# A change to a kernel

A Trainium2 kernel in raw Bass. Each change is traced through the code before it is run; then its result is given, and at the end why.

## The inputs

From the reference program:

~~~python
D_MODEL = 2048
BATCH = 1
SEQ = 256
DEPTH = 1
CHUNK = 64
Q_BLOCK = 128
MIX_WIDTH = D_MODEL
DIFF_HEADS = 4
DIFF_QK_DIM = 128
DIFF_V_DIM = 2 * DIFF_QK_DIM
DIFF_WIDTH = DIFF_HEADS * DIFF_V_DIM
GMLP_CHUNK = 128
GMLP_GROUPS = 8
GMLP_GROUP_DIM = 128
GMLP_WIDTH = GMLP_GROUPS * GMLP_GROUP_DIM
IN_DIM = 3 * DIFF_HEADS * 2 * DIFF_QK_DIM // 2 * 2 // 2 * 1 + 0
IN_DIM = 2 * (DIFF_HEADS * 2 * DIFF_QK_DIM) + DIFF_WIDTH + 2 * GMLP_WIDTH
NUM_BUCKETS = 32
MAX_DISTANCE = 128
FFN_HIDDEN = ((8 * D_MODEL // 3 + 255) // 256) * 256
PLE_DIM = 256
EPS = 1e-6
NEG_INF = -1e30
N_META = 16
POOL_WIDTH = D_MODEL
POOL_WINDOWS = (2, 4, 8, 16)
N_POOL_GROUPS = len(POOL_WINDOWS)
POOL_GROUP = POOL_WIDTH // N_POOL_GROUPS
CONV_WIDTH = D_MODEL
CONV_K = 3
N_BRANCHES = 2
FFN_HIDDEN_2 = ((8 * D_MODEL // 3 + 255) // 256) * 256
IN_PROJ_WIDTH = POOL_WIDTH + 3 * CONV_WIDTH + N_BRANCHES * D_MODEL
_drawn_inputs = setup_inputs
def setup_inputs(seed=0):
    out = dict(first_inputs(seed))
    for name, value in second_inputs(seed + 1).items():
        if name != "x":
            out[name + "_2"] = value
    return out
def setup_inputs(seed=0):
    import zlib
    import numpy as np
    out = dict(_drawn_inputs(seed))
    spreads = {}
    factors = {'lambda_k1': 2.957,
     'lambda_q2': 2.884,
     'gmlp_ln_b': 7.168,
     'norm_mix_g_2': 2.977,
     'b_gate_2': 8.0,
     'pool_scale_2': 30.933,
     'norm_ffn_g_2': 14.984,
     'norm_final_g_2': 7.719}
    for name, (base, spread) in spreads.items():
        noise = np.random.default_rng([zlib.crc32(name.encode()), seed]).standard_normal(out[name].shape)
        drawn = base * np.exp(spread * noise) if base else spread * noise
        out[name] = __import__('jax').numpy.asarray(drawn.astype(out[name].dtype))
    for name, factor in factors.items():
        out[name] = (out[name] * factor).astype(out[name].dtype)
    return out
~~~

## The kernel

This version passes the check below. Parts that the changes do not touch are left out, as marked.

~~~python
import math
from contextlib import ExitStack
import numpy as np
import concourse.bass as bass
from concourse import mybir
ALU = mybir.AluOpType
ACT = mybir.ActivationFunctionType
AXX = mybir.AxisListType.X
F32 = mybir.dt.float32
F32R = mybir.dt.float32r
P = 128
D = 2048
T = 256
META = 16
TM = META + T
KT = D // P
GC = 512
MT = GC // P
HID = 5632
HEADS = 4
CHUNK = 64
EPS = 1e-6
QSCALE = 128 ** -0.5
LAM_INIT = 0.8 - 0.6 * math.exp(-0.3 * 0)
NEG = -1e30
LINE = 512
WINDOWS = (2, 4, 8, 16)
WIDEST_FIRST = (3, 2, 1, 0)
VT0 = META - 2
BROW = 576
TOKEN_AT = META + 16
TV = TM - VT0
LO_META = TM + T
RAWS = 4
RING = 4
AHEAD = 3
DVE_COLS = ((0, 640), (640, 1280))
ACT_COLS = ((1280, 1664), (1664, 2048))
V1 = {"attn": 0, "ffn": 16, "fin": 32, "mix2": 48, "ffn2": 64, "subln": 80, "ln_g": 82, "ln_b": 90}
V2 = {"bgate": 0, "pscale": 32, "conv": 48}
V1N, V1K, V2N = 98, 82, 96
X_BANK = (2, 3, 4, 5, 6, 7, 2, 3)
BAND = P + T
class Segment:
    def __init__(self, name, turns, kinds, pieces, reads, loads, peel=0):
        self.name, self.turns, self.kinds, self.pieces = name, turns, kinds, pieces
        self.reads = reads
        self.loads = loads
        self.peel = peel
        self.per_turn = pieces * len(kinds)
def schedule():
    s = []
    def add(*a, **k):
        s.append(Segment(*a, **k))
    def pair(w, col, row=0):
        return [(w, row, col, 2 * GC), (w, row, col + GC, 2 * GC)]
# ... lines 57 to 83 left out
def ffn(add, name, n, gate, up, down, kinds, layout):
    src = n - 4
    for c, groups in enumerate((4, 4, 3)):
        first = 4 * GC * c
        add(f"{name}_up{c}", groups, ["gate", "up"], 8, ("A", "halves", src),
            [(gate[0], 0, gate[1] + first, GC), (up[0], 0, up[1] + first, GC)], peel=0 if c else 1)
        add(f"{name}_down{c}", 2, [kinds[c]] * 2, 2 * groups, ("B", layout, n),
            [(down, first, 0, 2 * GC), (down, first, GC, 2 * GC)], peel=2 if c == 2 else 0)
        n += groups
    return n + 4 if kinds[2] == "res_gate" else n
PER = {
# ... lines 95 to 99 left out
MORE = {"res_ffn": 2, "res_ffn2": 2, "part": 1, "res_gate": 1, "gate": 1, "up": 1, "plgate": 3, "ga": 2, "gbr": 1,
        "cg": 1, "cb": 1, "cout": 1, "u2": 2, "cv": 0}
SIDE = {
# ... lines 103 to 114 left out
    for _step, _at in (("scores", 0), ("turn", 4), ("pv", 6), ("head_norm", 7), ("turn_out", 10)):
        _n = 1 + 6 * _head + _at
        SIDE.setdefault(("g", _n) if _n < 16 else ("u", _n - 16), []).append((_step, _head))
for _step, _at in (("norm_stats", 0), ("norm_root", 1), ("norm_scale", 2)):
    SIDE.setdefault(("u", _at), []).insert(0, _step)
SIDE.setdefault(("u", 14), []).append("gate_mix0")
EVERY_TURN = {("f2_up1", 0): (0, 248), ("f2_up2", 0): (0, 248), ("conv", 16): (0, P), ("conv", 40): (0, P)}
FIRST_TURN = {("f1_up0", 8): (0, P), ("f1_up0", 9): (1, P), ("f1_up0", 10): (2, P), ("pool", 0): (0, P), ("pool", 1): (1, P),
              ("f2_up0", 8): (0, P), ("conv", 17): (1, P), ("conv", 41): (1, P)}
def steps_of(seg, at, t):
    first = FIRST_TURN.get((seg.name, at)) if t == 0 else None
    return first or EVERY_TURN.get((seg.name, at))
class Tally:
    def __init__(self, sem):
        self.sem, self.n, self.turn, self.per = sem, 0, None, 0
    def mark(self, ins):
        ins.then_inc(self.sem, 1)
        self.n += 1
    def skip(self, k=1):
        self.n += k
    def now(self):
        return self.n if self.turn is None else self.turn * self.per + self.n
def turns_of(eng, seg, tallies, run, lead=0):
# ... lines 138 to 154 left out
def bass_two_blocks(nc, ins, out):
    SEGS, TOTAL = schedule()
    with ExitStack() as ctx:
        def sem(name):
            return ctx.enter_context(nc.semaphore(name))
        def sb(name, shape, dt=F32):
            return ctx.enter_context(nc.sbuf_tensor(name, shape, dt))
        def overlay(**shapes):
            with ExitStack() as own:
                return [own.enter_context(nc.sbuf_tensor(n, s[0], s[1])) if isinstance(s, tuple) else
                        own.enter_context(nc.sbuf_tensor(n, s, F32)) for n, s in shapes.items()]
        raw = sb("raw", [P, RAWS, 4, GC])
        hi = sb("hi", [P, RING, 2, GC], F32R)
        lo = sb("lo", [P, RING, 2, GC], F32R)
        rstd_meta = sb("rstd_meta", [P, META])
        tiny = sb("tiny", [P, 2, TM])
        A = sb("A", [P, KT, 2 * T], F32R)
# ... lines 172 to 176 left out
        B = sb("B", [P, KT, BROW], F32R)
# ... lines 178 to 180 left out
        ident = sb("ident", [P, P])
# ... lines 182 to 187 left out
        metaT = sb("metaT", [P, KT, META])
        p_in = sb("p_in", [P, 2, T])
        V, U, Gt, bias, wsT, bs_row, probs, probsT = overlay(
            V=[P, 2, 1024], U=[P, 8, T], Gt=[P, 2, 1024], bias=[P, HEADS, T], wsT=[P, 8, P], bs_row=[P, 8, P],
            probs=[P, 2, 3 * P], probsT=[P, 3 * P])
        o_head = work[:, 0:2, :]
        _, relb_in, meta_in, vin1, vin2, relb, onehot, lamv, rb = overlay(
            v_skip=[P, 2048 - 8], relb_in=[32, HEADS], meta_in=[META, D], vin1=[V1N, P], vin2=[V2N, P], relb=[32, HEADS, 32],
            onehot=[32, LINE], lamv=[P, 4, P], rb=[P, 2, P])
        _, ws_in = overlay(ws_skip=[P, 2 * 1024 + 2048 + 2048 + 1024 + 1024 + 1024], ws_in=[P, 8, P])
        silu_s, UP, _, PT = overlay(silu_s=[P, MT, T], UP=[P, KT, T], pad_pt=[P, 32], PT=([P, 2, 2 * T], F32R))
# ... lines 199 to 203 left out
        ps = ctx.enter_context(nc.psum_tensor("ps", [P, 8, 512], F32))
        skew = nc.dram_tensor("skewed_lines", [HEADS, P, LINE + 1], F32, kind="Internal").ap()
        raw_landed = [sem(f"raw_landed{i}") for i in range(RAWS)]
        hi_ready, lo_ready, pieces_used = sem("hi_ready"), sem("lo_ready"), sem("pieces_used")
        psum_free = sem("psum_free")
        act_ready = sem("act_ready")
        v_step, s_step = sem("v_step"), sem("s_step")
        to_act, to_dve = sem("to_act"), sem("to_dve")
        v_to_pe, s_to_pe, pe_done = sem("v_to_pe"), sem("s_to_pe"), sem("pe_done")
        consts_set, gain_landed, early_landed = sem("consts_set"), sem("attn_gain_landed"), sem("early_landed")
        gmlp_normed = sem("gmlp_normed")
        left_scaled = sem("left_scaled")
        half_done = sem("first_token_half_done")
        x_landed = [sem(f"x_landed{i}") for i in range(4)]
        x_kept = sem("x_kept")
        skew_written, bias_landed, late_landed, stored = (
            sem("skew_written"), sem("bias_landed"), sem("late_landed"), sem("stored"))
        NEARLY = 19
        block = ctx.enter_context(nc.Block())
        def gain(name, k):
            v, at = (vec1, V1[name]) if name in V1 else (vec2, V2[name])
            return v[:, bass.ds(k + at, 1)]
        def row_of(r, n):
            return r.unsqueeze(1).to_broadcast([P, n, r.shape[1]])
        def some(buf, k, n, a, b):
            return buf[:, bass.ds(k, n), a:b]
        def by_token(x):
            return x.rearrange("p k t -> p t k")
        R = r_row[:, META:TM]
# ... lines 233 to 240 left out
        def _(sp):
            def load_x(c):
                sp.dma_start(xtok[:, :, c * GC:(c + 1) * GC],
                             ins["x"][0].rearrange("(a p) d -> p a d", p=P)[:, :, c * GC:(c + 1) * GC]).then_inc(x_landed[c], 16)
            def small_loads():
                sp.dma_start(relb_in[:, :], ins["rel_bias"]).then_inc(early_landed, 16)
                sp.dma_start(onehot[:, :], ins["bucket_onehot"]).then_inc(early_landed, 16)
                sp.dma_start(ws_in[:, :, :], ins["gmlp_ws"][0].rearrange("g i j -> i g j")).then_inc(early_landed, 16)
                sp.dma_start(meta_in[:, :], ins["meta_tokens_2"]).then_inc(early_landed, 16)
                for j, name in enumerate(("lambda_q1", "lambda_k1", "lambda_q2", "lambda_k2")):
                    sp.dma_start(lamv[:, j, :], ins[name].to_broadcast([P, P])).then_inc(early_landed, 16)
                for name, src in (("ffn", ins["ffn_norm_g"][0]), ("fin", ins["final_norm_g"]), ("mix2", ins["norm_mix_g_2"]),
                                  ("ffn2", ins["norm_ffn_g_2"]), ("subln", ins["subln_g"][0]),
                                  ("ln_g", ins["gmlp_ln_g"][0]), ("ln_b", ins["gmlp_ln_b"][0])):
                    n = src.shape[0] // P
                    sp.dma_start(vin1[V1[name]:V1[name] + n, :], src.rearrange("(k p) -> k p", p=P)).then_inc(early_landed, 16)
                sp.dma_start(vin2[0:32, :], ins["b_gate_2"].rearrange("(k p) -> k p", p=P)).then_inc(early_landed, 16)
                sp.dma_start(vin2[32:48, :], ins["pool_scale_2"].rearrange("(k p) -> k p", p=P)).then_inc(early_landed, 16)
                sp.dma_start(vin2[48:96, :], ins["conv_w_2"].rearrange("c (k p) -> (c k) p", p=P)).then_inc(early_landed, 16)
                sp.dma_start(p_in[:, :, :], ins["p"][0, 0].rearrange("(a p) d -> p a d", p=P)).then_inc(early_landed, 16)
            def weights(name):
                w = ins[name]
                if name == "pool_w_2":
                    return w.rearrange("g (k p) n -> p (g k) n", p=P)
                return (w[0] if len(w.shape) == 3 else w).rearrange("(k p) n -> p k n", p=P)
            for seg in SEGS:
                def run(turn, t):
                    done = 0
                    for name, row, col, step in seg.loads if seg.name != "plup" else seg.loads[::2]:
                        for q in range(max(1, seg.pieces // 2)):
# ... lines 271 to 277 left out
                            if not isinstance(n, int) or n >= RAWS:
                                sp.wait_ge(lo_ready, n * 2 - 2 * RAWS + 2)
                            if seg.name == "plup":
                                src = weights(name)[:, :, col:col + 2 * GC].rearrange("p k (c n) -> p c k n", c=2)
                                for c in range(2):
                                    sp.dma_start(raw[:, slot, 2 * c:2 * c + 2, :], src[:, c]).then_inc(raw_landed[slot], 8 * 2)
                            else:
                                k = row // P + 4 * q
                                sp.dma_start(raw[:, slot, :, :], weights(name)[:, k:k + 4, bass.ds(turn * step + col, GC)]
                                             ).then_inc(raw_landed[slot], 16)
                assert seg.turns == 1 or seg.peel >= seg.turns - 1 or seg.per_turn // 2 % RAWS == 0, seg.name
                turns_of(sp, seg, {}, run)
            for a in range(2):
                for i, (c, e) in enumerate(DVE_COLS):
                    sp.wait_ge(left_scaled, 2 * a + i + 1)
                    sp.dma_start(out[0, a * P:(a + 1) * P, c:e], HT[:, a, c:e]).then_inc(stored, 16)
            sp.wait_ge(stored, 2 * 16 * (len(DVE_COLS) + len(ACT_COLS)))
        PLUP = next(s for s in SEGS if s.name == "plup")
        QK = next(s for s in SEGS if s.name == "qk")
        def landed(n):
            extra = [sum(16 for u in range(2) if (PLUP.p0 // 2 + u) % RAWS == s) for s in range(RAWS)]
            first = PLUP.p0 // 2
            slot = n % RAWS
            return 16 * (n // RAWS + 1) + (extra[slot] if n >= first else 0)
        @block.gpsimd
        def _(pool):
            pool.memset(ident[:, :], 0.0).then_inc(consts_set, 1)
            pool.memset(ones[:, :], 1.0).then_inc(consts_set, 1)
            pool.wait_ge(consts_set, 2)
            pool.affine_select(out=ident[:, :], in_=ident[:, :], compare_op=ALU.not_equal, fill=1.0,
                               base=0, pattern=[[-1, P]], channel_multiplier=1).then_inc(consts_set, 1)
        def first_tile(seg, turn, g):
            if seg.kinds == ["gate", "up"]:
                return turn * MT
            if "cv" in seg.kinds:
                return turn * 2 * MT + g // 3 * MT
            if seg.name in ("u2", "pool"):
                return WIDEST_FIRST[g] * MT
            return (turn * len(seg.kinds) + g) * MT
        def walk(eng, tallies, split, evacuate, side, last):
            at = {"split": AHEAD}
            for seg in SEGS:
                def run(turn, t):
                    base = seg.p0 + (t or 0) * seg.per_turn
                    def split_to(end):
                        while at["split"] < end:
                            n = turn * seg.per_turn + seg.p0 + at["split"]
                            if not isinstance(n, int) or n < TOTAL:
                                split(n, base + at["split"])
                            at["split"] += 1
                    for g, kind in enumerate(seg.kinds):
                        G = turn * len(seg.kinds) + seg.g0 + g
# ... lines 330 to 334 left out
                                def more():
                                    left[0] -= 1
                                    split_to(at["split"] + 1)
# ... lines 338 to 353 left out
        def _(act):
            asked, given, ready = Tally(to_act), Tally(to_dve), Tally(act_ready)
            own, pe_out, pe_in = Tally(s_step), Tally(pe_done), Tally(s_to_pe)
            def wait(tally):
                act.wait_ge(tally.sem, tally.now())
            def wait_alone(tally):
                act.wait_ge(tally.sem, tally.now())
                act.nop(nofuse=True)
            def split(n, slot):
                raw_slot = slot // 2 % RAWS
                if isinstance(n, int):
                    act.wait_ge(raw_landed[raw_slot], landed(n // 2))
                elif slot % 2 == 0 or slot < AHEAD:
                    act.wait_ge(raw_landed[raw_slot], turn_landed(n, slot))
                if not isinstance(n, int) or n >= RING:
                    act.wait_ge(pieces_used, n - RING + 1)
                act.activation(hi[:, slot % RING], raw[:, raw_slot, 2 * (slot % 2):2 * (slot % 2) + 2, :],
                               ACT.Copy).then_inc(hi_ready, 1)
            def turn_landed(n, slot):
                s = slot % (2 * RAWS)
                late = 16 * sum((PLUP.p0 // 2 + u) % RAWS == s // 2 for u in range(2)) if slot > PLUP.p0 else 0
                return (n - s) * (16 // (2 * RAWS)) + 16 + late
            def wait_group(G):
                act.wait_ge(psum_free, G + 1)
                act.nop(nofuse=True)
            def high_parts(buf, k, a, src, name, n=MT):
                for i in range(n):
                    last = act.activation(buf[:, bass.ds(k + i, 1), a:a + T], src(i), ACT.Copy, scale=gain(name, k + i))
                return last
            def residual_out(k, G):
                wait_group(G)
                given.mark(act.activation(some(A, k, 4, 0, T), some(h, k, 4, 0, T), ACT.Copy))
                ready.skip()
# ... lines 387 to 467 left out
            def log_exp_tables():
                if tables[0] != "log_exp":
                    act.preload_act_table_set("natural_log_exp_and_others")
                tables[0] = "log_exp"
            def with_function(out, x, function, **more):
                tables[0] = "other"
                return act.activation(out, x, function, **more)
            def rsqrt_start(var, mid, r):
                log_exp_tables()
                asked.skip()
                wait(asked)
                own.mark(act.activation(mid, var, ACT.Ln))
                wait(own)
                given.mark(act.activation(r, mid, ACT.Exp, scale=-0.5))
            def side(step, G, more):
# ... lines 483 to 560 left out
                elif step in ("turn_h0", "turn_h1"):
# ... lines 562 to 569 left out
                    if half:
                        act.dma_start(gfin_row[:, :], ins["norm_final_g_2"].unsqueeze(0).to_broadcast([P, D])).then_inc(late_landed, 16)
                else:
                    name, hd = step
# ... lines 574 to 604 left out
                        given.mark(last)
                        if hd % 2:
                            ready.skip()
            def high_x(u):
                pe_out.skip()
                wait(pe_out)
                given.mark(high_parts(A, 2 * u, 0, lambda i: ps[:, X_BANK[u], i * T:(i + 1) * T].unsqueeze(1), "attn", 2))
            act.dma_start(vin1[0:KT, :], ins["attn_norm_g"][0].rearrange("(k p) -> k p", p=P)).then_inc(gain_landed, 16)
            log_exp_tables()
            act.wait_ge(consts_set, 2)
            own.mark(act.activation(small[:, 57:58], ones[:, 0:1], ACT.Copy))
            pe_out.skip()
            asked.skip()
            wait(asked)
            for c in range(2):
                high_x(2 * c)
                high_x(2 * c + 1)
                ready.skip()
                if c == 0:
                    split(0, 0)
                split(c + 1, c + 1)
            def last():
                for a in range(2):
                    asked.skip()
                    wait(asked)
                    given.mark(act.activation(pb_copy[:, 2 * a:2 * a + 2, :], HT[:, a, D - GC:D].rearrange("p (a b) -> p a b", a=2),
                                              ACT.Square, accum_out=small[:, 43 + 4 * a:44 + 4 * a]))
                    act.wait_ge(to_dve, given.now())
                    own.mark(act.activation(small[:, 52 + a:53 + a], small[:, 43 + 4 * a:44 + 4 * a], ACT.Ln, scale=1.0 / D,
                                            bias=small[:, 38 + a:39 + a]))
                    wait(own)
                    given.mark(act.activation(r_tok[:, a:a + 1], small[:, 52 + a:53 + a], ACT.Exp, scale=-0.5))
                    asked.skip()
                    wait(asked)
                    for c, e in ACT_COLS:
                        own.mark(act.activation(HT[:, a, c:e], HT[:, a, c:e], ACT.Copy, scale=r_tok[:, a:a + 1]))
                    for i, (c, e) in enumerate(ACT_COLS):
                        act.wait_ge(s_step, own.now() - len(ACT_COLS) + i + 1)
                        act.dma_start(out[0, a * P:(a + 1) * P, c:e], HT[:, a, c:e]).then_inc(stored, 16)
            walk(act, {1: asked, 2: given, 3: ready}, split, evacuate, side, last)
        @block.vector
        def _(dve):
            own, asked, given, ready = Tally(v_step), Tally(to_act), Tally(to_dve), Tally(act_ready)
            pe_out, pe_in = Tally(pe_done), Tally(v_to_pe)
            def wait(tally):
                dve.wait_ge(tally.sem, tally.now())
            def step(ins):
                own.mark(ins)
                wait(own)
            def hand(ins):
                asked.mark(ins)
            def split(n, slot):
                dve.wait_ge(hi_ready, n + 1)
                if not isinstance(n, int) or n >= RING:
                    dve.wait_ge(pieces_used, n - RING + 1)
                dve.tensor_tensor(lo[:, slot % RING], raw[:, slot // 2 % RAWS, 2 * (slot % 2):2 * (slot % 2) + 2, :],
                                  hi[:, slot % RING], ALU.subtract).then_inc(lo_ready, 1)
            def sums_done(end):
                dve.wait_ge(pieces_used, end)
                wait(given)
                wait(ready)
            def free_sums(ins, G):
                ins.then_inc(psum_free, 1)
                dve.wait_ge(psum_free, G + 1)
            def low_parts(buf, k, a, src, name, n=MT):
                for i in range(n):
                    last = dve.scalar_tensor_tensor(out=buf[:, bass.ds(k + i, 1), a + T:a + 2 * T],
                                                    in0=src(i), scalar=gain(name, k + i), in1=buf[:, bass.ds(k + i, 1), a:a + T],
                                                    op0=ALU.mult, op1=ALU.subtract)
                return last
            def add_squares(src, row):
                step(dve.tensor_reduce(tiny[:, row, 0:T], by_token(src), AXX, ALU.add))
                step(dve.tensor_tensor(sumsq[:, row, :], sumsq[:, row, :], tiny[:, row, 0:T], ALU.add))
            def residual_out(k, meanwhile):
                hk = some(h, k, 4, 0, T)
                meanwhile()
                given.skip()
                wait(given)
                ready.mark(dve.tensor_tensor(some(A, k, 4, T, 2 * T), hk, some(A, k, 4, 0, T), ALU.subtract))
# ... lines 684 to 834 left out
            def times_gain(gi):
                dve.wait_ge(late_landed, 32)
                x = HT[:, :, bass.ds(gi * GC, GC)]
                dve.tensor_tensor(x, x, row_of(gfin_row[:, bass.ds(gi * GC, GC)], 2), ALU.mult)
            def finish_split(buf, k):
                given.skip()
                wait(given)
                ready.mark(dve.tensor_tensor(some(buf, k, 4, T, 2 * T), work[:, :, :], some(buf, k, 4, 0, T), ALU.subtract))
            def rsqrt(var, mid, r, src, scale, meanwhile=lambda: None):
                hand(dve.tensor_scalar(var, src, scale, EPS, ALU.mult, ALU.add))
                dve.wait_ge(to_act, asked.now())
                meanwhile()
                given.skip()
                wait(given)
                return newton(var, mid, r)
            def newton(var, mid, r):
                step(dve.tensor_tensor(mid, r, r, ALU.mult))
                step(dve.scalar_tensor_tensor(out=mid, in0=mid, scalar=-0.5, in1=var, op0=ALU.mult, op1=ALU.mult))
                return dve.scalar_tensor_tensor(out=r, in0=mid, scalar=1.5, in1=r, op0=ALU.add, op1=ALU.mult)
            def side(what, G, more):
# ... lines 855 to 867 left out
                elif what == "copy_relb":
                    dve.wait_ge(early_landed, 16 * NEARLY)
                    pe_in.mark(dve.tensor_copy(relb[:, :, :], relb_in[:, :].unsqueeze(2).to_broadcast([32, HEADS, 32])))
                elif what == "first_v":
# ... lines 872 to 887 left out
                elif what == "row_out":
                    dve.wait_ge(pe_done, pe_out.now() - 1)
                    pe_in.mark(dve.tensor_copy(R, ps[:, 3, 0:T]))
                    wait(pe_in)
                elif what == "read_bias":
                    pass
# ... lines 894 to 898 left out
                elif what == "ws_out":
# ... lines 900 to 902 left out
                    dve.tensor_copy(vec1[:, :], ps[:, 6, T:T + V1K])
                    dve.tensor_copy(ln_cols[:, :], ps[:, 6, T + V1K:T + V1N])
                    dve.tensor_copy(vec2[:, :], ps[:, 6, T + P:T + P + V2N])
                    pe_in.mark(dve.tensor_copy(metaT[:, :, :], ps[:, 6, 0:KT * META].rearrange("p (k t) -> p k t", k=KT)))
                    wait(pe_in)
                elif what == "meta_squares":
                    step(dve.tensor_tensor(tiny[:, 0, 0:KT * META], metaT[:, :, :].rearrange("p k t -> p (k t)"),
# ... lines 910 to 962 left out
                elif what in ("gate_mix0", "gate_mix1"):
                    c = int(what[-1])
                    wait(pe_in)
                    wait(given)
                    x = V8[:, 4 * c:4 * c + 4, :]
# ... lines 968 to 1014 left out
                elif what in ("turn_h0", "turn_h1"):
                    pe_out.skip()
                    if what == "turn_h1":
                        dve.wait_ge(s_to_pe, 1 + HEADS + 2)
                else:
                    name, hd = what
# ... lines 1021 to 1065 left out
                            ready.mark(last)
                        else:
                            step(last)
            def low_x(u):
                given.skip()
                wait(given)
                return low_parts(A, 2 * u, 0, lambda i: ps[:, X_BANK[u], i * T:(i + 1) * T].unsqueeze(1), "attn", 2)
# ... lines 1073 to 1075 left out
            hand(dve.tensor_copy(vec1[:, 0:KT], ps[:, 1, 0:KT]))
            dve.wait_ge(to_act, asked.now())
            pe_out.skip(4)
            for c in range(2):
                low_x(2 * c)
                ready.mark(low_x(2 * c + 1))
                if c == 0:
                    split(0, 0)
                split(c + 1, c + 1)
            def last():
                b0 = 4 * ((SEGS[-1].g0 + MT - 1) % 2)
                squares = small[:, 40:48].rearrange("p (a g) -> p a g", a=2)
                step(dve.tensor_reduce(small[:, 58:60], squares[:, :, 0:MT - 1], AXX, ALU.add))
                step(dve.tensor_scalar(small[:, 38:40], small[:, 58:60], 1.0 / D, EPS, ALU.mult, ALU.add))
                step(dve.tensor_scalar(small[:, 60:62], small[:, 38:40], -0.5, None, ALU.mult))
                for a in range(2):
                    if a == 0:
                        dve.wait_ge(half_done, 1)
                    else:
                        dve.wait_ge(pieces_used, TOTAL)
                    x = HT[:, a, D - GC:D]
                    hand(dve.tensor_tensor(x, x, ps[:, b0 + a, :], ALU.add))
                    given.skip()
                    wait(given)
                    r = r_tok[:, a:a + 1]
                    own.mark(dve.scalar_tensor_tensor(out=small[:, 36 + a:37 + a], in0=small[:, 43 + 4 * a:44 + 4 * a], scalar=-0.5 / D,
                                                      in1=small[:, 60 + a:61 + a], op0=ALU.mult, op1=ALU.add))
                    own.mark(dve.tensor_tensor(x, x, gfin_row[:, D - GC:D], ALU.mult))
                    given.skip()
                    wait(given)
                    wait(own)
                    step(dve.scalar_tensor_tensor(out=small[:, 62 + a:63 + a], in0=r, scalar=small[:, 36 + a:37 + a], in1=r,
                                                  op0=ALU.mult, op1=ALU.mult))
                    hand(dve.scalar_tensor_tensor(out=r, in0=small[:, 62 + a:63 + a], scalar=1.5, in1=r, op0=ALU.add, op1=ALU.mult))
                    dve.wait_ge(to_act, asked.now())
                    for c, e in DVE_COLS:
                        dve.tensor_scalar(HT[:, a, c:e], HT[:, a, c:e], r, None, ALU.mult).then_inc(left_scaled, 1)
            walk(dve, {0: own, 1: asked, 2: given, 3: ready}, split, evacuate, side, last)
        @block.tensor
        def _(pe):
            done, v_in, s_in = Tally(pe_done), Tally(v_to_pe), Tally(s_to_pe)
            def wait(tally):
                pe.wait_ge(tally.sem, tally.now())
            def busy(n):
                for _ in range(n):
                    pe.transpose(ps[:, 0, 0:P], ident[:, :], ident[:, :])
            def turn_x(u):
                for i in range(2):
                    for a in range(2):
                        k = 2 * u + i
                        last = pe.transpose(ps[:, X_BANK[u], i * T + a * P:i * T + (a + 1) * P], xtok[:, a, k * P:(k + 1) * P], ident[:, :])
                done.mark(last)
            pe.wait_ge(consts_set, 3)
            busy(12)
            pe.wait_ge(gain_landed, 16)
            done.mark(pe.transpose(ps[:, 1, 0:KT], vin1[0:KT, :], ident[0:KT, 0:KT]))
            for c in range(2):
                pe.wait_ge(x_landed[c], 16)
                turn_x(2 * c)
                turn_x(2 * c + 1)
                if c == 0:
                    busy(12)
            def high(slot, kk, m):
                return hi[:, slot % RING, kk, m * P:(m + 1) * P]
            def low(slot, kk, m):
                return lo[:, slot % RING, kk, m * P:(m + 1) * P]
            def activations(buf, layout):
                return {"A": A, "B": {"halves": B_halves, "token": B_token}.get(layout, B), "PT": PT}[buf]
            def two_passes(seg, g):
                layout = seg.reads[1]
                return layout in ("halves", "wide_halves") or (layout == "conv" and seg.kinds[g] == "cb")
            def highs(seg, g, j, slot, b0, n, steps):
                buf, layout, _ = seg.reads
                X = activations(buf, layout)
                at = 0 if layout == "halves" else META
                pe.wait_ge(hi_ready, n + 1)
                for kk in range(2):
                    k = 2 * j + kk + (4 * WIDEST_FIRST[g] if seg.name == "pool" else 0)
                    for part in range(2):
                        x = X[:, k, at + part * T:at + (part + 1) * T]
                        for m in range(MT):
                            if steps and kk == 0 and part == 1 and m == steps[0]:
                                for a, b in ((0, steps[1]), (steps[1], T)):
                                    pe.matmul(ps[:, b0 + m, a:b], high(slot, kk, m), x[:, a:b], start=False, stop=False)
                            else:
                                pe.matmul(ps[:, b0 + m, 0:T], high(slot, kk, m), x, start=j == 0 and kk == 0 and part == 0, stop=False)
            def lows(seg, g, j, slot, b0, n):
                buf, layout, _ = seg.reads
                X = activations(buf, layout)
                pe.wait_ge(lo_ready, n + 1)
                for kk in range(2):
                    k = 2 * j + kk + (4 * WIDEST_FIRST[g] if seg.name == "pool" else 0)
                    Xh = X[:, k, 0:T] if layout == "halves" else X[:, k, META:TM]
                    for m in range(MT):
                        last = pe.matmul(ps[:, b0 + m, 0:T], low(slot, kk, m), Xh, start=False,
                                         stop=j == seg.pieces - 1 and kk == 1)
                last.then_inc(pieces_used, 1)
            def piece(seg, g, j, slot, b0, n):
                buf, layout, _ = seg.reads
                X = activations(buf, layout)
                pe.wait_ge(lo_ready, n + 1)
                for kk in range(2):
                    k = 2 * j + kk + (4 * WIDEST_FIRST[g] if seg.name == "pool" else 0)
                    first = j == 0 and kk == 0
                    final = j == seg.pieces - 1 and kk == 1
                    if layout == "token":
                        for a in range(2):
                            Xh, Xl = X[:, k, a * P:(a + 1) * P], X[:, k, T + a * P:T + (a + 1) * P]
                            to = ps[:, b0 + a, :]
                            pe.matmul(to, Xh, hi[:, slot % RING, kk, :], start=first, stop=False)
                            pe.matmul(to, Xh, lo[:, slot % RING, kk, :], start=False, stop=False)
                            last = pe.matmul(to, Xl, hi[:, slot % RING, kk, :], start=False, stop=final)
                        continue
                    for m in range(MT):
                        Wh, Wl = high(slot, kk, m), low(slot, kk, m)
                        Xh, Xl = X[:, k, 0:T], X[:, k, T:2 * T]
                        to = ps[:, b0 + m // 2, (m % 2) * T:(m % 2 + 1) * T]
                        pe.matmul(to, Wh, Xh, start=first and m % 2 == 0, stop=False, skip_group_check=True)
                        pe.matmul(to, Wh, Xl, start=False, stop=False, skip_group_check=True)
                        last = pe.matmul(to, Wl, Xh, start=False, stop=final, skip_group_check=True)
                last.then_inc(pieces_used, 1)
            def with_meta(seg, g, j, slot, b0, n):
                ahead = META if seg.reads[1] == "wide" else META - VT0
                first, final = j == 0, j == seg.pieces - 1
                pe.wait_ge(hi_ready, n + 1)
                for kk in range(2):
                    for m in range(MT):
                        pe.matmul(ps[:, b0 + m, 0:ahead + T], high(slot, kk, m), B[:, 2 * j + kk, META - ahead:TM],
                                  start=first and kk == 0, stop=False, skip_group_check=True)
                for kk in range(2):
                    for m in range(MT):
                        pe.matmul(ps[:, b0 + m, ahead:ahead + T + ahead], high(slot, kk, m), B[:, 2 * j + kk, TM:TM + T + ahead],
                                  start=False, stop=False, skip_group_check=True)
                pe.wait_ge(lo_ready, n + 1)
                for kk in range(2):
                    for m in range(MT):
                        last = pe.matmul(ps[:, b0 + m, 0:ahead + T], low(slot, kk, m), B[:, 2 * j + kk, META - ahead:TM],
                                         start=False, stop=final and kk == 1, skip_group_check=True)
                last.then_inc(pieces_used, 1)
            def side(seg, what, G):
# ... lines 1216 to 1222 left out
                elif what in ("turn_x2", "turn_x3"):
                    c = int(what[-1])
                    pe.wait_ge(x_landed[c], 16)
                    if c == 3:
                        pe.wait_ge(x_kept, 1)
# ... lines 1228 to 1237 left out
                elif what == "turn_ws":
                    wait(v_in)
                    pe.transpose(ps[:, 6, T:T + V1N], vin1[:, :], ident[0:V1N, 0:V1N])
                    pe.transpose(ps[:, 6, T + P:T + P + V2N], vin2[:, :], ident[0:V2N, 0:V2N])
                    for g in range(8):
                        pe.transpose(ps[:, 2 + g // 4, (g % 4) * P:(g % 4 + 1) * P], ws_in[:, g, :], ident[:, :])
                    for k in range(KT):
                        last = pe.transpose(ps[:, 6, k * META:(k + 1) * META], meta_in[:, k * P:(k + 1) * P], ident[0:META, 0:META])
                    done.mark(last)
                elif what == "first_ffn_rstd":
                    b = 4 * ((G + 1) % 2)
                    pe.wait_ge(act_ready, seg.reads[2] + 4)
                    pe.wait_ge(psum_free, G)
                    pe.matmul(ps[:, b, 0:META], ones[:, :], rstd_meta[:, :], start=True, stop=True)
# ... lines 1252 to 1282 left out
                elif what in ("ffn_rstd", "double_rstd"):
                    b = 4 * ((G + 1) % 2)
                    pe.wait_ge(act_ready, seg.reads[2] + 4)
                    pe.wait_ge(psum_free, G)
                    for i in range(1 if what == "ffn_rstd" else 2):
# ... lines 1288 to 1331 left out
            def last_pieces(seg, b0):
                first = seg.pieces - RING
                for a in range(2):
                    for j in range(first, seg.pieces):
                        n = TOTAL - seg.pieces + j
                        if a == 0:
                            pe.wait_ge(lo_ready, n + 1)
                        for kk in range(2):
                            k = 2 * j + kk
# ... lines 1341 to 1349 left out
            for seg in SEGS:
                def run(turn, t):
                    for g, kind in enumerate(seg.kinds):
                        G = turn * len(seg.kinds) + seg.g0 + g
# ... lines 1354 to 1362 left out
                        for j in range(seg.pieces - RING if at_end else seg.pieces):
                            n = turn * seg.per_turn + seg.p0 + g * seg.pieces + j
                            slot = seg.p0 + g * seg.pieces + j + (t or 0) * seg.per_turn
                            chunk = g if seg.name == "pool" else j // 2
                            if seg.name == "pool" and j == 0 or seg.name not in ("pool", "plup") and g == 0 and j % 2 == 0:
                                pe.wait_ge(act_ready, seg.reads[2] + chunk + 1)
                            beside = SIDE.get((seg.name, g * seg.pieces + j), ()) if t == 0 else ()
                            if seg.reads[1] == "wide" or seg.reads[1] == "conv" and not two_passes(seg, g):
                                with_meta(seg, g, j, slot, b0, n)
                            elif not two_passes(seg, g):
                                piece(seg, g, j, slot, b0, n)
                            else:
                                highs(seg, g, j, slot, b0, n, steps_of(seg, g * seg.pieces + j, t))
                                lows(seg, g, j, slot, b0, n)
# ... lines 1377 to 1381 left out
def bucket_onehot():
    rel = np.arange(LINE) - (T - 1)
    n = np.abs(rel)
    large = 8 + (np.log(np.maximum(n, 1).astype(np.float32) / np.float32(8)) / np.float32(math.log(16)) * np.float32(8)).astype(np.int32)
    bucket = np.where(rel > 0, 16, 0) + np.where(n < 8, n, np.minimum(large, 15))
    return (bucket[None, :] == np.arange(32)[:, None]).astype(np.float32)
_INS = ["x", "p", "w_in", "w_out", "attn_norm_g", "ffn_norm_g", "final_norm_g", "lambda_q1", "lambda_k1", "lambda_q2",
# ... lines 1389 to 1391 left out
def kernel(**inputs):
# ... lines 1393 to 1395 left out
    arrays, ins = {}, {}
    for name in _INS + ["bucket_onehot"]:
        a = np.ascontiguousarray(inputs[name]) if name in inputs else bucket_onehot()
        arrays[f"in_{name}_dram"] = a
        ins[name] = nc.dram_tensor(f"in_{name}_dram", a.shape, mybir.dt.from_np(a.dtype), kind="ExternalInput").ap()
    out = nc.dram_tensor("out_dram", (1, T, D), F32, kind="ExternalOutput").ap()
# ... lines 1402 to 1405 left out
~~~

## The check

Each version is built for the chip and then run in the instruction-level simulator with its race detector on. The run must end, and the outputs must be finite and agree with the reference within bounds. A version can fail by a data race, a semaphore race, a deadlock, NaN or inf, wrong values, a read of memory that it has not written, or a refusal by the build. The simulator fills memory that was never written with NaN and refuses most reads of bytes that still belong to an earlier tile. The race detector takes semaphore waits and drains, with what follows from them, as order. Queue order serves between TensorE's matmuls and transposes, except in the row-tile case below; on another engine it does not order a compute instruction's write after an earlier compute instruction's read, whatever the distance. It also counts as data races, when nothing orders them, two engines on one PSUM bank and 32-partition quadrant, reads included; two matmuls from different row tiles of one tiling mode into one bank and quadrant; and two Pool instructions in which different Q7 cores both read or both write the same 16 partitions, the cores being counted from each operand's start partition. A wait on an engine's compute instruction covers its earlier compute instructions. Most reads of SBUF or PSUM bytes last written under another tensor's name are refused, padding included.

## Change 1, to the kernel above

~~~diff
--- before.py
+++ after.py
@@ -115,11 +115,13 @@
     for _step, _at in (("scores", 0), ("turn", 4), ("pv", 6), ("head_norm", 7), ("turn_out", 10)):
         _n = 1 + 6 * _head + _at
         SIDE.setdefault(("g", _n) if _n < 16 else ("u", _n - 16), []).append((_step, _head))
-for _step, _at in (("norm_stats", 0), ("norm_root", 1), ("norm_scale", 2)):
+for _step, _at in (("norm_stats", 0), ("norm_scale", 2)):
     SIDE.setdefault(("u", _at), []).insert(0, _step)
+SIDE.setdefault(("u", 1), []).append("norm_root")
 SIDE.setdefault(("u", 14), []).append("gate_mix0")
 EVERY_TURN = {("f2_up1", 0): (0, 248), ("f2_up2", 0): (0, 248), ("conv", 16): (0, P), ("conv", 40): (0, P)}
 FIRST_TURN = {("f1_up0", 8): (0, P), ("f1_up0", 9): (1, P), ("f1_up0", 10): (2, P), ("pool", 0): (0, P), ("pool", 1): (1, P),
+              ("u", 2): (0, P), ("u", 4): (0, P), ("u", 8): (0, P), ("u", 11): (0, P),
               ("f2_up0", 8): (0, P), ("conv", 17): (1, P), ("conv", 41): (1, P)}
 def steps_of(seg, at, t):
     first = FIRST_TURN.get((seg.name, at)) if t == 0 else None
@@ -192,7 +194,7 @@
             probs=[P, 2, 3 * P], probsT=[P, 3 * P])
         o_head = work[:, 0:2, :]
         _, relb_in, meta_in, vin1, vin2, relb, onehot, lamv, rb = overlay(
-            v_skip=[P, 2048 - 8], relb_in=[32, HEADS], meta_in=[META, D], vin1=[V1N, P], vin2=[V2N, P], relb=[32, HEADS, 32],
+            v_skip=[P, 2048 - 8], relb_in=[32, HEADS], meta_in=[P, 2 * P], vin1=[V1N, P], vin2=[V2N, P], relb=[32, HEADS, 32],
             onehot=[32, LINE], lamv=[P, 4, P], rb=[P, 2, P])
         _, ws_in = overlay(ws_skip=[P, 2 * 1024 + 2048 + 2048 + 1024 + 1024 + 1024], ws_in=[P, 8, P])
         silu_s, UP, _, PT = overlay(silu_s=[P, MT, T], UP=[P, KT, T], pad_pt=[P, 32], PT=([P, 2, 2 * T], F32R))
@@ -216,9 +218,10 @@
         half_done = sem("first_token_half_done")
         x_landed = [sem(f"x_landed{i}") for i in range(4)]
         x_kept = sem("x_kept")
+        first_raw, first_hi, first_lo = sem("first_raw_piece_landed"), sem("first_half_piece_hi"), sem("first_half_piece_lo")
         skew_written, bias_landed, late_landed, stored = (
             sem("skew_written"), sem("bias_landed"), sem("late_landed"), sem("stored"))
-        NEARLY = 19
+        NEARLY = 26
         block = ctx.enter_context(nc.Block())
         def gain(name, k):
             v, at = (vec1, V1[name]) if name in V1 else (vec2, V2[name])
@@ -246,7 +249,9 @@
                 sp.dma_start(relb_in[:, :], ins["rel_bias"]).then_inc(early_landed, 16)
                 sp.dma_start(onehot[:, :], ins["bucket_onehot"]).then_inc(early_landed, 16)
                 sp.dma_start(ws_in[:, :, :], ins["gmlp_ws"][0].rearrange("g i j -> i g j")).then_inc(early_landed, 16)
-                sp.dma_start(meta_in[:, :], ins["meta_tokens_2"]).then_inc(early_landed, 16)
+                for c in range(8):
+                    sp.dma_start(meta_in[c * META:(c + 1) * META, :],
+                                 ins["meta_tokens_2"][:, 2 * c * P:2 * (c + 1) * P]).then_inc(early_landed, 16)
                 for j, name in enumerate(("lambda_q1", "lambda_k1", "lambda_q2", "lambda_k2")):
                     sp.dma_start(lamv[:, j, :], ins[name].to_broadcast([P, P])).then_inc(early_landed, 16)
                 for name, src in (("ffn", ins["ffn_norm_g"][0]), ("fin", ins["final_norm_g"]), ("mix2", ins["norm_mix_g_2"]),
@@ -281,6 +286,10 @@
                                 src = weights(name)[:, :, col:col + 2 * GC].rearrange("p k (c n) -> p c k n", c=2)
                                 for c in range(2):
                                     sp.dma_start(raw[:, slot, 2 * c:2 * c + 2, :], src[:, c]).then_inc(raw_landed[slot], 8 * 2)
+                            elif isinstance(n, int) and n == 0:
+                                src = weights(name)[:, 0:4, col:col + GC]
+                                sp.dma_start(raw[:, 0, 0:2, :], src[:, 0:2]).then_inc(first_raw, 16)
+                                sp.dma_start(raw[:, 0, 2:4, :], src[:, 2:4]).then_inc(raw_landed[0], 16)
                             else:
                                 k = row // P + 4 * q
                                 sp.dma_start(raw[:, slot, :, :], weights(name)[:, k:k + 4, bass.ds(turn * step + col, GC)]
@@ -605,6 +614,13 @@
                         given.mark(last)
                         if hd % 2:
                             ready.skip()
+            def first_piece():
+                pe_out.skip()
+                wait(pe_out)
+                act.wait_ge(first_raw, 16)
+                for kk in range(2):
+                    given.mark(high_parts(A, kk, 0, lambda i: ps[:, X_BANK[0], kk * T:(kk + 1) * T].unsqueeze(1), "attn", 1))
+                    act.activation(hi[:, 0, kk, :], raw[:, 0, kk, :], ACT.Copy).then_inc(hi_ready if kk else first_hi, 1)
             def high_x(u):
                 pe_out.skip()
                 wait(pe_out)
@@ -616,13 +632,14 @@
             pe_out.skip()
             asked.skip()
             wait(asked)
-            for c in range(2):
-                high_x(2 * c)
-                high_x(2 * c + 1)
-                ready.skip()
-                if c == 0:
-                    split(0, 0)
-                split(c + 1, c + 1)
+            first_piece()
+            high_x(1)
+            ready.skip()
+            split(1, 1)
+            high_x(2)
+            high_x(3)
+            ready.skip()
+            split(2, 2)
             def last():
                 for a in range(2):
                     asked.skip()
@@ -903,7 +920,8 @@
                     dve.tensor_copy(vec1[:, :], ps[:, 6, T:T + V1K])
                     dve.tensor_copy(ln_cols[:, :], ps[:, 6, T + V1K:T + V1N])
                     dve.tensor_copy(vec2[:, :], ps[:, 6, T + P:T + P + V2N])
-                    pe_in.mark(dve.tensor_copy(metaT[:, :, :], ps[:, 6, 0:KT * META].rearrange("p (k t) -> p k t", k=KT)))
+                    pe_in.mark(dve.tensor_copy(metaT[:, :, :].rearrange("p (c i) t -> p c i t", i=2),
+                                                 ps[:, 6, 0:KT * META].rearrange("p (i c t) -> p c i t", i=2, c=8)))
                     wait(pe_in)
                 elif what == "meta_squares":
                     step(dve.tensor_tensor(tiny[:, 0, 0:KT * META], metaT[:, :, :].rearrange("p k t -> p (k t)"),
@@ -1066,6 +1084,13 @@
                             ready.mark(last)
                         else:
                             step(last)
+            def first_piece():
+                for kk in range(2):
+                    given.skip()
+                    wait(given)
+                    low_parts(A, kk, 0, lambda i: ps[:, X_BANK[0], kk * T:(kk + 1) * T].unsqueeze(1), "attn", 1)
+                    dve.wait_ge(hi_ready if kk else first_hi, 1)
+                    dve.tensor_tensor(lo[:, 0, kk, :], raw[:, 0, kk, :], hi[:, 0, kk, :], ALU.subtract).then_inc(lo_ready if kk else first_lo, 1)
             def low_x(u):
                 given.skip()
                 wait(given)
@@ -1076,12 +1101,12 @@
             hand(dve.tensor_copy(vec1[:, 0:KT], ps[:, 1, 0:KT]))
             dve.wait_ge(to_act, asked.now())
             pe_out.skip(4)
-            for c in range(2):
-                low_x(2 * c)
-                ready.mark(low_x(2 * c + 1))
-                if c == 0:
-                    split(0, 0)
-                split(c + 1, c + 1)
+            first_piece()
+            ready.mark(low_x(1))
+            split(1, 1)
+            low_x(2)
+            ready.mark(low_x(3))
+            split(2, 2)
             def last():
                 b0 = 4 * ((SEGS[-1].g0 + MT - 1) % 2)
                 squares = small[:, 40:48].rearrange("p (a g) -> p a g", a=2)
@@ -1126,15 +1151,13 @@
                         last = pe.transpose(ps[:, X_BANK[u], i * T + a * P:i * T + (a + 1) * P], xtok[:, a, k * P:(k + 1) * P], ident[:, :])
                 done.mark(last)
             pe.wait_ge(consts_set, 3)
-            busy(12)
+            busy(16)
             pe.wait_ge(gain_landed, 16)
             done.mark(pe.transpose(ps[:, 1, 0:KT], vin1[0:KT, :], ident[0:KT, 0:KT]))
-            for c in range(2):
-                pe.wait_ge(x_landed[c], 16)
-                turn_x(2 * c)
-                turn_x(2 * c + 1)
-                if c == 0:
-                    busy(12)
+            pe.wait_ge(x_landed[0], 16)
+            turn_x(0)
+            turn_x(1)
+            busy(16)
             def high(slot, kk, m):
                 return hi[:, slot % RING, kk, m * P:(m + 1) * P]
             def low(slot, kk, m):
@@ -1170,15 +1193,23 @@
                         last = pe.matmul(ps[:, b0 + m, 0:T], low(slot, kk, m), Xh, start=False,
                                          stop=j == seg.pieces - 1 and kk == 1)
                 last.then_inc(pieces_used, 1)
-            def piece(seg, g, j, slot, b0, n):
+            def piece(seg, g, j, slot, b0, n, steps=None):
                 buf, layout, _ = seg.reads
                 X = activations(buf, layout)
-                pe.wait_ge(lo_ready, n + 1)
+                if isinstance(n, int) and n == 0:
+                    pe.wait_ge(first_lo, 1)
+                else:
+                    pe.wait_ge(lo_ready, n + 1)
                 for kk in range(2):
                     k = 2 * j + kk + (4 * WIDEST_FIRST[g] if seg.name == "pool" else 0)
                     first = j == 0 and kk == 0
                     final = j == seg.pieces - 1 and kk == 1
                     if layout == "token":
+                        if isinstance(n, int) and n == 0 and kk == 1:
+                            pe.wait_ge(x_landed[1], 16)
+                            turn_x(2)
+                            turn_x(3)
+                            pe.wait_ge(lo_ready, 1)
                         for a in range(2):
                             Xh, Xl = X[:, k, a * P:(a + 1) * P], X[:, k, T + a * P:T + (a + 1) * P]
                             to = ps[:, b0 + a, :]
@@ -1191,7 +1222,8 @@
                         Xh, Xl = X[:, k, 0:T], X[:, k, T:2 * T]
                         to = ps[:, b0 + m // 2, (m % 2) * T:(m % 2 + 1) * T]
                         pe.matmul(to, Wh, Xh, start=first and m % 2 == 0, stop=False, skip_group_check=True)
-                        pe.matmul(to, Wh, Xl, start=False, stop=False, skip_group_check=True)
+                        for a, b in ((0, steps[1]), (steps[1], T)) if steps and kk == 0 and m == steps[0] else ((0, T),):
+                            pe.matmul(to[:, a:b], Wh, Xl[:, a:b], start=False, stop=False, skip_group_check=True)
                         last = pe.matmul(to, Wl, Xh, start=False, stop=final, skip_group_check=True)
                 last.then_inc(pieces_used, 1)
             def with_meta(seg, g, j, slot, b0, n):
@@ -1241,8 +1273,8 @@
                     pe.transpose(ps[:, 6, T + P:T + P + V2N], vin2[:, :], ident[0:V2N, 0:V2N])
                     for g in range(8):
                         pe.transpose(ps[:, 2 + g // 4, (g % 4) * P:(g % 4 + 1) * P], ws_in[:, g, :], ident[:, :])
-                    for k in range(KT):
-                        last = pe.transpose(ps[:, 6, k * META:(k + 1) * META], meta_in[:, k * P:(k + 1) * P], ident[0:META, 0:META])
+                    for i in range(2):
+                        last = pe.transpose(ps[:, 6, i * P:(i + 1) * P], meta_in[:, i * P:(i + 1) * P], ident[:, :])
                     done.mark(last)
                 elif what == "first_ffn_rstd":
                     b = 4 * ((G + 1) % 2)
@@ -1364,13 +1396,16 @@
                             n = turn * seg.per_turn + seg.p0 + g * seg.pieces + j
                             slot = seg.p0 + g * seg.pieces + j + (t or 0) * seg.per_turn
                             chunk = g if seg.name == "pool" else j // 2
-                            if seg.name == "pool" and j == 0 or seg.name not in ("pool", "plup") and g == 0 and j % 2 == 0:
+                            if seg.name == "v":
+                                if g == 0 and j % 2 == (j < 2):
+                                    pe.wait_ge(act_ready, chunk + 1)
+                            elif seg.name == "pool" and j == 0 or seg.name not in ("pool", "plup") and g == 0 and j % 2 == 0:
                                 pe.wait_ge(act_ready, seg.reads[2] + chunk + 1)
                             beside = SIDE.get((seg.name, g * seg.pieces + j), ()) if t == 0 else ()
                             if seg.reads[1] == "wide" or seg.reads[1] == "conv" and not two_passes(seg, g):
                                 with_meta(seg, g, j, slot, b0, n)
                             elif not two_passes(seg, g):
-                                piece(seg, g, j, slot, b0, n)
+                                piece(seg, g, j, slot, b0, n, steps_of(seg, g * seg.pieces + j, t))
                             else:
                                 highs(seg, g, j, slot, b0, n, steps_of(seg, g * seg.pieces + j, t))
                                 lows(seg, g, j, slot, b0, n)
~~~

### Trace

1. The hunks, in order.
- `SIDE`: `norm_root` is appended at ("u", 1), not inserted first; `FIRST_TURN` gains four "u" entries (0, P).
- `meta_in` goes from [16, 2048] to [128, 256]; the later overlay tensors move down.
- New semaphores `first_raw`, `first_hi`, `first_lo`; `NEARLY` 19 to 26.
- Meta load: eight DMAs on `early_landed`.
- Load n == 0 splits: `raw[:,0,0:2]` on `first_raw`, `raw[:,0,2:4]` on `raw_landed[0]`.
- ScalarE `first_piece`: `A` rows 0, 1 from `X_BANK[0]` = bank 2, `hi` slot 0; prologue reordered.
- `metaT` copy gets a new view of bank 6.
- VectorE `first_piece`: low halves of `A` from bank 2, `lo` slot 0; prologue reordered.
- TensorE prologue: `busy(16)` twice; `turn_x(2)`, `turn_x(3)` move into `piece` at n == 0, kk == 1.
- `piece`: n == 0 waits on `first_lo`; `steps` splits a matmul.
- `turn_ws`: two 128-wide meta transposes.
- `act_ready` wait for segment "v" moves from j = 0 to j = 1.

2. `early_landed` count. Old: 4 + 4 lambdas + 7 vectors + 3 `vin2` + `p_in` = 19, matching `NEARLY = 19`. One DMA becomes eight: 26, so `16 * NEARLY` is again the full count.

3. Meta layout. DMA c writes `meta_in[16c+t, j] = meta[t, 256c+j]`. Transpose i puts `meta[t, 256c+128i+p]` at partition p, column `128i+16c+t`. The view `"p (i c t) -> p c i t"` stores it at k = 2c+i, and 128(2c+i) = 256c+128i. Check c = 7, i = 1: k = 15, feature 1920+p, correct. All 128 partitions are written (8 × 16), and columns 0:256 of bank 6 are the same as before.

4. Overlay shift. `meta_in` shrinks from 2048 to 256 floats per partition, so `vin1` through `rb` move down by 1792. Nominal offsets: `meta_in` from about 2048, the rest (128+128+128+512+512+256) ending near 3970, against about 5760 before. They now sit inside `U` (2048 to 4096), where the old `meta_in` lay, not inside `Gt`. `U` is presumably written in segment "u", which `SIDE` places after "g"; the last uses of `lamv` and `rb` are in `side`, left out. `ws_in` at 9216 is untouched.

5. Weight load 0. `raw_landed[0]` still gains 16 from load 0, now for rows 2:4. `split(1, 1)` waits `landed(0)` = 16 and reads `raw[:,0,2:4]`; `first_piece` waits `first_raw` ≥ 16 for rows 0:2. Later `landed` values are unchanged. Slot 0 is refilled after `lo_ready` ≥ 2, which follows both halves by VectorE order.

6. Tallies. ScalarE `given`: old prologue 4 marks, new 2 + 3 = 5. VectorE skips: 2 in `first_piece`, 3 in `low_x`, also 5. `pe_done`: vin1 transpose 1, `turn_x` 2 to 5; ScalarE skips 1 + 1 + 3 = 5. `hi_ready` reaches 1 at kk = 1, then 2 and 3 through `split`; `lo_ready` likewise. `ready` gets two marks on each side. Counts agree.

7. Deadlock? ScalarE `high_x(2)` waits `pe_done` ≥ 4, given inside piece 0 at kk = 1. Before that TensorE needs `first_lo`, which needs `given` 1 and `first_hi`, both issued ahead of `high_x(2)`. The `act_ready` test `j % 2 == (j < 2)` holds at j = 1 (≥ 1), j = 2 (≥ 2), j = 4, 6 (≥ 3, 4), not at j = 0. `act_ready` 2 needs `turn_x(3)`, issued in piece 0. No cycle, provided "v" is first with layout "token"; `schedule` is left out.

8. TensorE inputs of piece 0. kk = 0 reads `A[:,0]`, `hi[:,0,0]`, `lo[:,0,0]`: `first_lo` comes from the VectorE subtract after `low_parts`, and a wait on an engine's compute instruction covers its earlier compute instructions; `given` 1 and `first_hi` cover the ScalarE writes. kk = 1 is closed by `pe.wait_ge(lo_ready, 1)`. The moved transposes write banks 4 and 5, apart from banks 0 and 1 if `b0` = 0 (its line is left out).

9. Bank 2 in the two `first_piece` functions. Call G the value of `to_dve` before them. ScalarE runs:
- S1: `high_parts(A, 0, …)` reads `ps[:, 2, 0:256]`, marks G+1.
- S2: `activation(hi[:, 0, 0, :], raw…)`, increments `first_hi`.
- S3: `high_parts(A, 1, …)` reads `ps[:, 2, 256:512]`, marks G+2.
- S4: `hi[:, 0, 1, :]`, increments `hi_ready`.

VectorE runs:
- wait G+1; V1: `low_parts(A, 0, …)` reads `ps[:, 2, 0:256]`.
- wait `first_hi`; V2: subtract into `lo[:, 0, 0]`.
- wait G+2; V3: reads `ps[:, 2, 256:512]`.

Is V1 ordered against S3? V1 waits only for S1. The wait for G+2 stands after V1 and orders V3 alone. In the other direction, ScalarE's waits in `first_piece` are `wait(pe_out)` and `act.wait_ge(first_raw, 16)`, both before the loop, and `high_parts` holds none; S3 waits on nothing VectorE increments. Both operands span 128 partitions, so all four quadrants of bank 2 are shared.

10. Do disjoint columns or read-only access excuse it? The Trainium skill, "PSUM — Partial Sum Buffer", states that a ScalarE read against a VectorE read on one bank and quadrant raises the collision error, whether or not the columns are disjoint; the check counts reads too. The old `high_x(0)` read both halves and marked `given` on its last activation, so `low_x(0)` began after ScalarE had left bank 2. The per-kk mark removes that. The missing order is structural: V1 and S3 are unordered on every schedule.

11. Remaining places. `high_x(1)`/`low_x(1)` on bank 3, and banks 4 and 5, keep one mark after both ScalarE reads. The split matmul for ("u", 2), (4), (8), (11): `to[:, 0:128]` and `to[:, 128:256]` with `start=False`, after the `Wh, Xh` matmul over the same 256 columns set the bits, so both halves accumulate the same sum. Moving `norm_root` behind the head steps at ("u", 1) changes tally order; `side` and `walk` are left out. `busy(16)` writes bank 0 on TensorE alone, queue-ordered before piece 0.

12. Weighing. Counts, meta layout and TensorE waits close. The overlay shift and the `norm_root` order rest on unprinted lines and would surface later. The unordered pair V1 and S3 on PSUM bank 2 is certain from printed lines and lies in the prologue, ahead of every segment. The forecast is a data race: a PSUM bank conflict between VectorE's `low_parts` for kk = 0 and ScalarE's `high_parts` for kk = 1.

Verdict before the run: it fails with a data race (chance of passing: 6 in 100).

### Result

The version failed with a data race.

~~~text
PsumBankConflict: PSUM bank conflict (core 0): DVE READ(ps) and the earlier Activation READ(ps) both use PSUM bank 2, partitions 0-31, and nothing orders them: the earlier instruction is Activation instruction #5 and engine DVE is only synchronized with Activation instructions through #3.
Prior Instruction I-1909 : ACT Activation out=[dt.float32r@A_set+512:[[8192, 128], [1, 256]]] in=[dt.float32@ps_set+1280:[[4096, 128], [1, 256]], 0, dt.float32@vec1_set+1:[[82, 128], [1, 1]], 0] func=ActivationFunctionType.Copy  update:S[to_dve]++1
Current Instruction I-5118 : DVE TensorScalarPtr wait:S[to_dve]>=1 out=[dt.float32r@A_set+256:[[8192, 128], [1, 256]]] in=[dt.float32@ps_set+1024:[[4096, 128], [1, 256]], dt.float32@vec1_set:[[82, 128], [1, 1]], dt.float32r@A_set:[[8192, 128], [1, 256]]] op0=AluOpType.mult reverse0=False op1=AluOpType.subtract reverse1=False apply_transpose=False is_tensor_scalar_addr=False is_scalar_tensor_tensor=True is_tensor_tensor_scan=False negate_second_output=False 
~~~

## Trying a fix

Step 9 found it. ACT I-1909, at `ps_set+1280` (bank 2, second half), is its S3; DVE I-5118, at `ps_set+1024` with `to_dve` >= 1, is its V1. DVE is synchronized through Activation #3, while S3 is #5. One mark after both reads must precede V1.

~~~diff
--- before.py
+++ after.py
@@ -616,9 +616,7 @@
                             ready.skip()
             def first_piece():
-                pe_out.skip()
-                wait(pe_out)
+                high_x(0)
                 act.wait_ge(first_raw, 16)
                 for kk in range(2):
-                    given.mark(high_parts(A, kk, 0, lambda i: ps[:, X_BANK[0], kk * T:(kk + 1) * T].unsqueeze(1), "attn", 1))
                     act.activation(hi[:, 0, kk, :], raw[:, 0, kk, :], ACT.Copy).then_inc(hi_ready if kk else first_hi, 1)
             def high_x(u):
@@ -1086,7 +1084,7 @@
                             step(last)
             def first_piece():
+                given.skip()
+                wait(given)
                 for kk in range(2):
-                    given.skip()
-                    wait(given)
                     low_parts(A, kk, 0, lambda i: ps[:, X_BANK[0], kk * T:(kk + 1) * T].unsqueeze(1), "attn", 1)
                     dve.wait_ge(hi_ready if kk else first_hi, 1)
~~~

`high_x(0)` marks `to_dve` only after both ScalarE reads of bank 2, and VectorE takes that mark before its first read, so neither read pair can overlap. Both `given` tallies now add four in the prologue, as in the passing kernel. The half-piece semaphores still let TensorE start at kk == 0. The remaining risk is hidden faults: the overlay shift, the moved `norm_root`, and `turn_x` inside `piece` rest on left-out lines. Chance of passing: 77 in 100.

The patched version passed the check.

The pass confirms that the bank 2 reads are now ordered; it tests no hunk alone, and the patched version was not run on a chip. The patch cures the fault. It gives up the per-half mark: VectorE's kk = 0 read now waits for both ScalarE reads. "One mark after both reads must precede V1" is too strong: holding S3 until V1 is done would also order them. The prologue handoffs of banks 3, 4 and 5 already mark after both ScalarE reads.

## Why change 1 failed

The deciding rule is the check's: two engines on one bank and quadrant count as a race when nothing orders them, reads included. The Trainium skill, "PSUM — Partial Sum Buffer", agrees, and adds status 1004 and mostly wrong data; on a chip the result would be at risk whenever the two reads overlap in time (not run). Before the change, the single `given` mark on the last activation of `high_x(0)` kept `low_x(0)` out of the bank until ScalarE had left it.

The trace in hindsight. Step 9 decided it, with G equal to 0, and step 10 supplied the bank rule. Steps 4, 7, 8 and 11 rested on left-out lines (`side`, `schedule`, `b0`, `walk`), step 4 also on the guess about where `U` is written. The patched version keeps the overlay shift, the `norm_root` order, the moved `act_ready` wait and the moved transposes unchanged, and its run showed no fault in them. Step 6 counts five `given` marks for the failing version; the patched version has four on each side. The two `ready` marks in step 6 are VectorE's; ScalarE's tally only skips two.

To carry over. When a handoff between two engines over one PSUM bank and quadrant is cut into marks for its parts, check that the first engine's next access to that bank and quadrant is ordered, in either direction, against the second engine's access for the previous part. Disjoint columns and read-only access do not separate two engines on one bank and quadrant.
